# A change to a kernel

A Trainium2 kernel in Tile. Each change is traced through the code before it is run; then its result is given, and at the end why.

## The inputs

From the reference program:

~~~python
D_MODEL = 1024
BATCH = 1
SEQ = 256
DEPTH = 2
CHUNK = 64
N_META = 16
EPS = 1e-6
GLA_HEADS = 4
GLA_DV = D_MODEL // 2 // GLA_HEADS
GLA_DK = GLA_DV // 2
GLA_LOWRANK = 16
GLA_TAU = 16.0
FOX_DH = 64
FOX_HEADS = D_MODEL // 2 // FOX_DH
Q_BLOCK = 128
FORGET_BIAS_INIT = 4.0
D_FF = 128 * (-(-8 * D_MODEL // (3 * 128)))
CONV_W = 3
GLA_WIDTH = GLA_HEADS * GLA_DV
FOX_WIDTH = FOX_HEADS * FOX_DH
MIX_WIDTH = GLA_WIDTH + FOX_WIDTH
IN_SIZES = (GLA_HEADS * GLA_DK, GLA_HEADS * GLA_DK, GLA_WIDTH, GLA_WIDTH, GLA_LOWRANK,
            FOX_WIDTH, FOX_WIDTH, FOX_WIDTH, FOX_HEADS)
N_IN = sum(IN_SIZES)
DEPTH_2 = 1
ATTN_HEADS = 8
ATTN_KV_HEADS = 2
ATTN_HEAD_DIM = 64
Q_PER_KV = ATTN_HEADS // ATTN_KV_HEADS
WINDOW = 128
ATTN_BLOCK = WINDOW
ATTN_WIDTH = ATTN_HEADS * ATTN_HEAD_DIM
KV_WIDTH = ATTN_KV_HEADS * ATTN_HEAD_DIM
HGRN_HEADS = 4
HGRN_KEY_DIM = 128
HGRN_VAL_DIM = 128
HGRN_WIDTH = HGRN_HEADS * HGRN_VAL_DIM
HGRN_KEY_WIDTH = HGRN_HEADS * HGRN_KEY_DIM
def setup_inputs(seed=0):
    out = dict(first_inputs(seed))
    for name, value in second_inputs(seed + 1).items():
        if name != "x":
            out[name + "_2"] = value
    return out
def setup_inputs(seed=0):
    import zlib
    import numpy as np
    out = dict(_drawn_inputs(seed))
    spreads = {}
    factors = {'gla_norm': 2.797,
     'ln1_pre_2': 4.45,
     'ln1_post_2': 8.0,
     'ln2_post_2': 36.013,
     'attn_sinks_2': 21.648,
     'attn_out_norm_2': 5.398,
     'hgrn_lb_2': 8.0,
     'hgrn_out_norm_2': 8.0,
     'b_router_group_2': 3.673,
     'b_router_expert_2': 6.757}
    for name, (base, spread) in spreads.items():
        noise = np.random.default_rng([zlib.crc32(name.encode()), seed]).standard_normal(out[name].shape)
        drawn = base * np.exp(spread * noise) if base else spread * noise
        out[name] = __import__('jax').numpy.asarray(drawn.astype(out[name].dtype))
    for name, factor in factors.items():
        out[name] = (out[name] * factor).astype(out[name].dtype)
    return out
~~~

## The kernel

This version passes the check below. Parts that the changes do not touch are left out, as marked.

~~~python
from contextlib import ExitStack
import concourse.bass as bass
import concourse.tile as tile
from concourse import mybir
from concourse._compat import with_exitstack
F32 = mybir.dt.float32
F32R = mybir.dt.float32r
BF = mybir.dt.bfloat16
I32 = mybir.dt.int32
U32 = mybir.dt.uint32
AF = mybir.ActivationFunctionType
OP = mybir.AluOpType
AX = mybir.AxisListType
PSUM = bass.MemoryType.PSUM
NEG = -1e30
NT = 272
NM = 16
EPS = 1e-6
@with_exitstack
def kernel_body(ctx: ExitStack, tc: tile.TileContext, a: dict, out: bass.AP, dump=None):
    nc = tc.nc
    ctx.enter_context(tc.manual_schedule())
    pe, act, dve, pool, sp = nc.tensor, nc.scalar, nc.vector, nc.gpsimd, nc.sync
    def sb_pool(name, side="left", scope=ctx, **kw):
        return scope.enter_context(tc.tile_pool(name=name, bufs=1, side=side, **kw))
    const = sb_pool("const")
    state = sb_pool("state")
    small = sb_pool("small")
    ring = sb_pool("ring")
    ps_scope = ctx.enter_context(ExitStack())
    ps = ps_scope.enter_context(tc.tile_pool(name="ps", bufs=1, space=PSUM))
    split_scope = ctx.enter_context(ExitStack())
    xp = sb_pool("xp", "right", split_scope)
    split = sb_pool("split", "right", split_scope)
    slots_scope = ctx.enter_context(ExitStack())
    const1 = sb_pool("const1", "right", slots_scope)
    slots = sb_pool("slots", "right", slots_scope)
    def bank(tag, bufs, shape=(128, 512), dtype=F32):
        return ps.tile(list(shape), dtype, name=tag, tag=tag, bufs=bufs)
    def mm_bank(shape=(128, NT)):
        return bank("mm", 2, shape)
    def at_bank(shape=(128, 512)):
        return bank("at", 2, shape)
    def lg_bank(shape=(128, 512)):
        return bank("lg", 2, shape)
    def slot(tag, bufs, dtype=F32, n=NT, name=None):
        return slots.tile([128, n], dtype, name=name or tag, tag=tag, bufs=bufs)
    def sm(shape, name, bufs=2, dtype=F32):
        return small.tile(list(shape), dtype, name=name, tag=name, bufs=bufs)
    RING = 5
    def raw_tile(pl=ring, bufs=RING, tag="raw"):
        return pl.tile([128, 2048], F32, name="raw", tag=tag, bufs=bufs)
    ones = const1.tile([128, NT], BF)
    pool.memset(ones, 1.0)
    jp = const1.tile([128, 128], F32)
    pool.iota(jp, pattern=[[1, 128]], base=0, channel_multiplier=-1, allow_small_or_imprecise_dtypes=True)
    xmeta = raw_tile()[:16, :1024]
    xtok = raw_tile().rearrange("p (i d) -> p i d", i=2)
    def x_load(c):
        for i in range(2):
            cs = slice(c * 512, c * 512 + 512)
            sp.dma_start(xtok[:, i, cs], a["x"][0, i * 128:(i + 1) * 128, cs])
    x_load(0)
    act.dma_start(xmeta, a["meta_tokens"])
    where = {}
    groups = [["attn_norm", "b_alpha"], ["ffn_norm", "gla_norm", "fox_norm", "final_norm", "c_2", "b_ada_2"],
              ["ln1_pre_2", "ln1_post_2", "ln2_pre_2", "ln2_post_2", "attn_out_norm_2", "hgrn_lb_2",
               "hgrn_out_norm_2"]]
    vrow, vcol, nrow, vdma = [], [], [], [[], [], []]
    for g, names in enumerate(groups):
        r = slots.tile([128, NT], F32, name="vrow", tag="tmp", bufs=8)
        n = 0
        for name in names:
            v = a[name].rearrange("(k p) -> k p", p=128) if len(a[name].shape) == 1 else \
                a[name].rearrange("l (k p) -> (l k) p", p=128)
            m = v.shape[0]
            vdma[g].append((r[n:n + m, :128], v))
            where[name] = (g, n, m)
            n += m
        vrow.append(r), nrow.append(n)
        vcol.append(const.tile([128, n], F32, name="vcol%d" % g))
    for o, v in vdma[0]:
        act.dma_start(o, v)
    ready = const.tile([128, 1], F32)
    dve.memset(ready, 0.0)
    act.activation(ready, ready, AF.Copy)
    w_au = const1.tile([16, 2, 256], F32)
    act.dma_start(w_au, a["w_alpha_up"].rearrange("l r c -> r l c"))
    bfor = const.tile([128, 2], F32)
    dve.memset(bfor, 0.0)
    for g in (32, 64, 96):
        act.dma_start(bfor[g:g + 8, :], a["b_forget"].rearrange("l h -> h l"))
    W = {"q": [], "next": 0, "tiles": {}, "from": {}}
    def wsm_load(l, eng):
        wsm = slots.tile([128, 8, 128], F32, name="wsm", tag="wsm", bufs=1)
        (pool if l else dve).memset(wsm, 0.0)
        wl = a["w_in"][l].rearrange("(k p) m -> p k m", p=128)
        eng.dma_start(wsm[:, :, 0:16], wl[:, :, 1536:1552])
        eng.dma_start(wsm[:, :, 32:40], wl[:, :, 3088:3096])
        W["tiles"][l, "sm"] = wsm
    def wsm_copy(l):
        wsm = W["tiles"][l, "sm"]
        for g in (64, 96):
            dve.tensor_copy(wsm[:, :, g:g + 8], wsm[:, :, 32:40])
    ident = const.tile([128, 128], F32)
    dve.tensor_scalar(ident, jp, 0.0, None, op0=OP.is_equal)
    invd = const.tile([128, 1], F32)
    dve.memset(invd, 1.0 / 1024)
    nhalf = const.tile([128, 16], F32)
    dve.memset(nhalf, -0.5)
    def to_cols(g):
        pt = at_bank((128, 128))
        n = nrow[g]
        pe.transpose(pt[:, 0:n], vrow[g][:n, :128], ident[:n, :n])
        act.activation(vcol[g], pt[:, :n], AF.Copy)
    def cols(name):
        g, r0, n = where[name]
        return vcol[g][:, r0:r0 + n]
    def col(name, i):
        return cols(name)[:, i:i + 1]
    def stream_add(key, shape, ap):
        W["q"].append((key, shape, ap))
    def stream_load(pl):
        if W["next"] == len(W["q"]):
            return
        key, shape, ap = W["q"][W["next"]]
        if callable(ap):
            ap = ap()
        t = raw_tile(*pl)
        n = 1
        for s in shape:
            n *= s
        v = t[:, :n]
        if len(shape) == 2:
            v = v.rearrange("p (k m) -> p k m", k=shape[0])
        if W["next"] == 0:
            sp.dma_start(v[:, 0:4, 0:128], ap[:, 0:4, 0:128])
            x_load(1)
            sp.dma_start(v[:, 4:8, 0:128], ap[:, 4:8, 0:128])
            sp.dma_start(v[:, :, 128:256], ap[:, :, 128:256])
        else:
            step = 256 if W["next"] == len(W["q"]) - 1 else shape[-1]
            for c in range(0, shape[-1], step):
                sp.dma_start(v[..., c:c + step], ap[..., c:c + step])
        W["tiles"][key] = v
        W["from"][key] = pl
        W["next"] += 1
    def stream_done(key):
        del W["tiles"][key]
        stream_load(W["from"].pop(key))
    def add_cols(key, w, c0, n=256):
        stream_add(key, (w.shape[0] // 128, n), w[:, c0:c0 + n].rearrange("(k p) m -> p k m", p=128))
    P = {"seq": [], "next": 0, "out": {}, "half": [], "used": 0, "pool": 4, "cap": 1 << 30}
    LA, SPLITS = 3, 4
    def piece_add(key, half):
        P["seq"].append((key, half))
    def piece_high(limit):
        while P["next"] < min(len(P["seq"]), limit, P["cap"]):
# ... lines 159 to 174 left out
            wh = split.tile([128, 8, 128], F32R, name="wh", tag="wh", bufs=SPLITS)[:, :kk]
# ... lines 176 to 179 left out
    def piece_low():
        for i, key, half, kk, srcs, wh in P["half"]:
            wl = split.tile([128, 8, 128], F32R, name="wl", tag="wl", bufs=SPLITS)[:, :kk]
# ... lines 183 to 192 left out
    def piece_take(ahead=LA):
        i = P["used"]
        P["used"] += 1
        piece_high(i + ahead if ahead < LA else i + 1 + LA)
        piece_low()
        return P["out"].pop(i)
    def piece_mm(po, piece, x, ks, tsl, first, last, off=0, late=False):
        wh, wl = piece
        n = len(ks)
        for j, k in enumerate(ks):
            xh, xl = x[k]
            f, e = first and j == 0, last and j == n - 1
            pe.matmul(po, wh[:, k - off], xh[:, tsl], start=f, stop=False)
            pe.matmul(po, wh[:, k - off], xl[:, tsl], start=False, stop=False)
            if not late:
                pe.matmul(po, wl[:, k - off], xh[:, tsl], start=False, stop=e)
        for j, k in enumerate(ks if late else ()):
            pe.matmul(po, wl[:, k - off], x[k][0][:, tsl], start=False, stop=last and j == n - 1)
    IN_TILES = [("fv0", 2576), ("fv1", 2832), ("fq0", 1552), ("fk0", 2064), ("fq1", 1808), ("fk1", 2320),
                ("gk", 256), ("gv0", 512), ("gv1", 768), ("gq", 0), ("gr0", 1024), ("gr1", 1280)]
    w_ada = a["w_ada_2"][0]
    def add_ada(g, k):
        stream_add(("ada", g, k), (2048,), w_ada[k * 128:(k + 1) * 128, g * 2048:(g + 1) * 2048])
# ... lines 216 to 237 left out
            for g, (k0, kn) in enumerate(((0, 8), (8, 8), (16, 6))):
                if l == 1 and j * 3 + g < 8:
                    add_ada(2, j * 3 + g)
                add_cols((l, "d", j, g), a["w_down"][l][k0 * 128:(k0 + kn) * 128], j * 256)
                piece_add((l, "d", j, g), 0), piece_add((l, "d", j, g), 1)
    w_in2, w_out2 = a["w_in_2"][0], a["w_out_2"][0]
    for j in (5, 6, 2, 0, 1, 3, 4, 7, 8, 9, 10):
        add_cols((2, "i", j), w_in2, j * 256)
        if j == 1:
            for m in range(4):
                piece_add((2, "q", m), 0)
        elif j != 0:
            piece_add((2, "i", j), 0), piece_add((2, "i", j), 1)
    for j in range(4):
        stream_add((2, "o", j), (2, 1024), w_out2[j * 256:(j + 1) * 256].rearrange("(k p) m -> p k m", p=128))
        piece_add((2, "o", j), 0), piece_add((2, "o", j), 1)
    FIXED, WIDE = 8, 12
    GROUPS = [(x, x + 1) for x in range(0, FIXED, 2)]
    for n, x in enumerate(range(WIDE, 32, 4)):
        GROUPS.append(tuple(range(x, x + 4)))
        if FIXED + 2 * n < WIDE:
            GROUPS.append((FIXED + 2 * n, FIXED + 2 * n + 1))
    def expert_src(n, x):
        w = a["w_exp_%s_2" % n][0]
        if x < FIXED:
            return w[x].rearrange("(k p) m -> p k m", p=128)
        def src():
            e = nc.values_load(W["order"][0:1, x - FIXED:x - FIXED + 1], engines=[mybir.EngineType.SP], min_val=FIXED,
                               max_val=31)
            return w.rearrange("e (k p) m -> e p k m", p=128)[bass.ds(e, 1)].rearrange("e p k m -> (e p) k m")
        return src
    for group in GROUPS:
        for n in ("gate", "up", "down"):
            for x in group:
                stream_add((3, n, x), (8, 256) if n != "down" else (2, 1024), expert_src(n, x))
    R1 = (ring, RING)
    for i in range(RING - 2):
        stream_load(R1)
        if i == 0:
            wsm_load(0, sp)
        if i == 1:
            for o, v in vdma[1] + vdma[2]:
                sp.dma_start(o, v)
    hT = state.tile([128, 8, NT], F32)
    def xslot(tag):
        return xp.tile([128, NT], F32R, name=tag, tag=tag, bufs=8)
    def split_x(src, g, n=NT):
        xh, xl = xslot("xh"), xslot("xl")
        act.activation(xh[:, :n], src, AF.Copy, scale=g)
        dve.scalar_tensor_tensor(xl[:, :n], src, g, xh[:, :n].bitcast(F32), op0=OP.mult, op1=OP.subtract)
        return xh, xl
    def sq_acc(acc, src, first):
        if first:
            act.activation(acc, src, AF.Square)
        else:
            sq = slot("tmp", 8)[:, :acc.shape[1]]
            act.activation(sq, src, AF.Square)
            dve.tensor_tensor(acc, acc, sq, op=OP.add)
    def rms_cols(acc, n):
        offs = [0, 128, n - 128] if n > 256 else [0, 128]
        m = len(offs)
        pm = at_bank((128, m))
        for i, o in enumerate(offs):
            pe.matmul(pm[:, i:i + 1], acc[:, o:o + 128], invd, start=True, stop=True)
        xx, r3 = sm((128, 3), "xx"), sm((128, 3), "r3")
        dve.tensor_scalar(xx[:, :m], pm, EPS, None, op0=OP.add)
        pool.tensor_tensor(r3[:, :m], xx[:, :m], nhalf[:, :m], op=OP.pow)
        return r3, offs
    def spread(r3, offs, n, pl=None):
        pr = at_bank((128, n))
        for i, o in enumerate(offs):
            pe.transpose(pr[:, o:o + 128], r3[:, i:i + 1].to_broadcast([128, 128]), ident)
        rbc = (pl or slots).tile([128, NT], F32, name="rbc", tag="rbc", bufs=1 if pl else 2)
        act.activation(rbc[:, :n], pr, AF.Copy)
        return rbc
    warm = at_bank((128, NT))
    for _ in range(16):
        pe.matmul(warm, ones[:, 0:128], ones, start=True, stop=True)
    to_cols(0)
    acc = slot("acc", 2)
    ALL = slice(0, NT)
    xs = []
    pts = []
    def x_copy(k):
        if k % 2:
            act.activation(hT[:, k], pts[k], AF.Copy)
        else:
            dve.tensor_copy(hT[:, k], pts[k])
    key, half = P["seq"][0]
    v = W["tiles"][key][:, :, 0:128]
    wh = split.tile([128, 8, 128], F32R, name="wh", tag="wh", bufs=SPLITS)
    P["half"].append((0, key, half, 8, [(slice(0, 128), v)], wh))
    P["next"] = 1
    for k in range(8):
# ... lines 332 to 336 left out
        xh, xl = xslot("xh"), xslot("xl")
        g = col("attn_norm", k)
        act.activation(xh, pt, AF.Copy, scale=g)
        dve.scalar_tensor_tensor(xl, pt, g, xh.bitcast(F32), op0=OP.mult, op1=OP.subtract)
# ... lines 341 to 344 left out
        if k in (2, 3):
            x_copy(k - 2)
    piece_low()
    piece_high(2)
    for k in range(2, 8):
        x_copy(k)
    piece_low()
    wsm_copy(0)
    for _ in range(2):
        stream_load(R1)
    def squares():
        for g in range(2):
            sq = slots.tile([128, 4, NT], F32, name="sq", tag=("fvt", "gvt")[g], bufs=1)
            act.activation(sq, hT[:, 4 * g:4 * g + 4], AF.Square)
            ac = slot("tmp", 8) if g else acc
            dve.tensor_reduce(ac, sq.rearrange("p k t -> p t k"), axis=AX.X, op=OP.add)
        dve.tensor_tensor(acc, acc, ac, op=OP.add)
    identb = const.tile([128, 128], BF)
    before = const.tile([128, 128], BF)
    onesb = const.tile([128, 128], BF)
    cmask = const1.tile([128, 128], BF)
    eqs = const1.tile([128, 4, 8], F32)
    nsel = const1.tile([128, 8, 128], BF)
    reset = const1.tile([128, NT], BF)
    cb = const1.tile([128, NT], BF)
    ccol = const1.tile([128, 4, 88], F32)
    ccolf = ccol.rearrange("p a b -> p (a b)")
    hgla = const.tile([128, 8], F32)
    def conv_col(l, j, c):
        o = (l * 3 + j) * 44 + c
        return ccolf[:, o:o + 1]
    def conv_bias(l, c):
        o = 264 + l * 44 + c
        return ccolf[:, o:o + 1]
    modT = const.tile([128, 48], F32)
    gains = const.tile([128, 4, 8], F32)
    shp = const.tile([128, 8, 2, 2], F32R)
    lt = const.tile([128, 5, 4], F32)
    sink = const.tile([128, 2, 8], F32)
    hgain = const.tile([128, 4], F32)
    crep = const1.tile([128, 8, 32], F32)
    ada_ps = {}
    def late_setup():
        to_cols(1), to_cols(2)
        pool.memset(reset, 1.0)
        pool.memset(reset[:, 0:1], 0.0)
        pool.memset(reset[:, 16:272:64], 0.0)
        pool.memset(cb, 0.0)
        iq = eqs[:, 3]
        pool.iota(iq, pattern=[[1, 8]], base=0, channel_multiplier=-1, allow_small_or_imprecise_dtypes=True)
        yield
        dve.tensor_scalar(identb, jp, 0.0, None, op0=OP.is_equal)
        dve.tensor_scalar(before, jp, 0.0, None, op0=OP.is_gt)
        pool.memset(onesb, 1.0)
        dve.tensor_scalar(cmask, jp, 0.0, NEG, op0=OP.is_gt, op1=OP.mult)
        for i in range(3):
            dve.tensor_scalar(eqs[:, i], iq, -32.0 * (i + 1), -1.0, op0=OP.is_equal, op1=OP.mult)
        yield
        dve.tensor_tensor(eqs[:, 0], eqs[:, 0], eqs[:, 1], op=OP.add)
        dve.tensor_tensor(eqs[:, 0], eqs[:, 0], eqs[:, 2], op=OP.add)
        dve.tensor_copy(nsel, eqs[:, 0, :, None].to_broadcast([128, 8, 128]))
        yield
    def later_setup():
        crow = slots.tile([88, 4, 128], F32, name="crow", tag="gob", bufs=2)
        cw = a["conv_w"].rearrange("l j (c p) -> (l j c) p", p=128)
        for i in range(3):
            sp.dma_start(crow[:, i], cw[i * 88:(i + 1) * 88])
        sp.dma_start(sink[:, 0], a["attn_sinks_2"].to_broadcast([128, 8]))
        sp.dma_start(crow[:, 3], a["conv_b"].rearrange("l (c p) -> (l c) p", p=128))
        for _ in range(3):
            yield
        pt = at_bank((128, 4, 88))
        for i in range(4):
            pe.transpose(pt[:, i], crow[:, i], ident[:88, :88])
        act.activation(ccol, pt, AF.Copy)
        yield
        dve.tensor_scalar(hgla, cols("gla_norm"), 0.5, None, op0=OP.mult)
        lbr = cols("hgrn_lb_2")
        dve.tensor_tensor(lt[:, 0], lbr[:, 0:4], lbr[:, 4:8], op=OP.max)
        dve.tensor_tensor(lt[:, 1], lbr[:, 0:4], lt[:, 0], op=OP.subtract)
        dve.tensor_tensor(lt[:, 2], lbr[:, 4:8], lt[:, 0], op=OP.subtract)
        yield
        th = sm((128, 8), "silu_c")
        act.activation(th, cols("c_2"), AF.Exp, scale=-1.0)
        act.activation(lt[:, 1:3], lt[:, 1:3], AF.Exp)
        yield
        dve.tensor_scalar(th, th, 1.0, None, op0=OP.add)
        dve.reciprocal(th, th)
        dve.tensor_tensor(th, th, cols("c_2"), op=OP.mult)
        dve.tensor_copy(crep, th[:, :, None].to_broadcast([128, 8, 32]))
        yield
# ... lines 436 to 442 left out
    def ada_step(g, k):
        if k == 0:
            ada_ps[g] = bank("o0", 1)
        w = W["tiles"][("ada", g, k)]
        for b in range(4):
            pe.matmul(ada_ps[g][32 * b:32 * b + 32, :], crep[:, k], w[:, b * 512:(b + 1) * 512],
                      start=k == 0, stop=k == 7, skip_group_check=True)
        stream_done(("ada", g, k))
        if k == 7:
            ada_ps[g, "m"] = slots.tile([128, 512], F32, name="mods", tag="osq", bufs=1)
            act.activation(ada_ps[g, "m"], ada_ps[g], AF.Copy)
    def ada_end(g):
        m = ada_ps[g, "m"]
        pt = at_bank((128, 4, 128))
        for s_ in range(4):
            pe.transpose(pt[:, s_], m[:, s_ * 128:(s_ + 1) * 128], ident)
        dve.tensor_tensor(modT[:, g * 16:(g + 1) * 16].rearrange("p (b s) -> p s b", b=4), pt[:, :, 0:128:32],
                          cols("b_ada_2")[:, g * 16:(g + 1) * 16].rearrange("p (b s) -> p s b", b=4), op=OP.add)
    def mod(i):
        return modT[:, i * 8:(i + 1) * 8]
# ... lines 463 to 465 left out
    def at(d, fn, *args, first=False):
        q = later.setdefault(now[0] + d, [])
        q.insert(0 if first else len(q), (fn, args))
    def tick(fill=True):
        now[0] += 1
        if fill:
            piece_high(P["used"] + 1 + LA)
        for fn, args in later.pop(now[0], []):
            fn(*args)
        if fill:
            piece_low()
    def flush():
        while later:
            tick(False)
    def pump(n=1):
        for _ in range(n):
            for g in list(live):
                try:
                    next(g)
                except StopIteration:
                    live.remove(g)
    def token_major(tag, chunks, meta_bank=at_bank):
        vt = slots.tile([128, 2, 512], F32, name=tag, tag=tag, bufs=1)
        vm = slots.tile([16, 512], F32, name=tag + "m", tag=tag + "m", bufs=1)
# ... lines 490 to 503 left out
    for l in range(2):
# ... lines 505 to 507 left out
        def fox_v():
            while "B" not in qkv:
                yield
            qkv["fvt"] = token_major("fvt", qkv["fv"], lg_bank)
            yield
        def fox():
            fvt, fvm = qkv["fvt"]
            o_t = [bank("o%d" % i, 1, (128, 8, 64)) for i in range(2)]
            den = [slots.tile([128, 8], F32, name="den", tag="den%d" % i, bufs=1) for i in range(3)]
# ... lines 517 to 534 left out
            def turn(j, i):
                for p in range(2):
# ... lines 537 to 543 left out
                    pT = slots.tile([128, 384], F32, name="pT", tag="pT", bufs=3)
# ... lines 545 to 547 left out
            def pv(j, i):
                for p in range(2):
                    h = 2 * j + p
                    pT = st.pop((h, i))
                    hs = slice(h * 64, h * 64 + 64)
                    pe.matmul(o_t[i][:, h], pT[:16, 0:128], fvm[:, hs], start=True, stop=False)
                    for b in range(i + 1):
                        pe.matmul(o_t[i][:, h], pT[:, 128 + b * 128:256 + b * 128], fvt[:, b, hs],
                                  start=False, stop=b == i)
            def norm(i):
                n = 16 if i == 2 else 128
                o = o_t[i]
                sq = slots.tile([128, 512], F32, name="osq", tag="osq", bufs=1)
                act.activation(sq[:n], o.rearrange("p a b -> p (a b)"), AF.Square)
                f = slots.tile([128, 4, 8], F32, name="nf", tag="nf", bufs=2)
# ... lines 563 to 570 left out
            def norm2(i, n, o, f):
                obs[i] = slots.tile([128, 8, 64], F32, name="ob", tag="ob", bufs=3)
                dve.tensor_tensor(obs[i][:n], o, f[:n, 3, :, None].to_broadcast([n, 8, 64]), op=OP.mult)
            lgs = []
            o_t.append(None)
            def meta1():
# ... lines 577 to 584 left out
                e = slots.tile([16, 8, 16], F32, name="em", tag="em", bufs=1)
# ... lines 586 to 592 left out
            def meta2(e):
                pt = at_bank((16, 8, 16))
                for h in range(8):
                    pe.transpose(pt[:, h], e[:, h], ident[:16, :16])
                pm = slots.tile([16, 8, 16], F32, name="pm", tag="pm", bufs=1)
                act.activation(pm, pt, AF.Copy)
                return pm
            def meta3(pm):
                o_t[2] = lg_bank((16, 8, 64))
                for h in range(8):
                    pe.matmul(o_t[2][:, h], pm[:, h], fvm[:, h * 64:h * 64 + 64], start=True, stop=True)
            todo = [(j, i) for j in range(4) for i in (0, 1)]
            nf = {}
            def meta():
                em = meta1()
                yield
                yield
                pm = meta2(em)
                yield
                meta3(pm)
                nf[2] = norm(2)
                yield
                yield
                yield
                norm2(2, *nf[2])
            for s in range(len(todo) + 8):
# ... lines 619 to 634 left out
                if s >= len(todo) + 6:
                    while obs[2] is None:
                        yield
                    for c in (0, 1) if s == len(todo) + 6 else (2, 3):
# ... lines 639 to 643 left out
                        mh, ml = slot("big", 44, F32R), slot("big", 44, F32R)
                        g = col("fox_norm", l * 4 + c)
                        act.activation(mh, pt, AF.Copy, scale=g)
                        dve.scalar_tensor_tensor(ml, pt, g, mh.bitcast(F32), op0=OP.mult, op1=OP.subtract)
                        mix[4 + c] = (mh, ml)
                yield
        def gla_k():
            Bc = qkv["B"]
            dB = [slot("big", 44, name="dB") for _ in range(2)]
            dec = slots.tile([128, 2, 4], F32, name="dec", tag="dec", bufs=2)
# ... lines 654 to 667 left out
            kdm = slots.tile([16, 256], F32, name="kdm", tag="osqm", bufs=1)
# ... lines 669 to 680 left out
        def gla_s():
# ... lines 682 to 686 left out
            S = [slot("big", 44, name="S")[:, :256].rearrange("p (a b) -> p a b", a=2) for c in range(5)]
# ... lines 688 to 706 left out
        def gla_o():
# ... lines 708 to 711 left out
            for par in range(2):
# ... lines 713 to 722 left out
                sq = slots.tile([128, 512], F32, name="osq", tag="osq", bufs=1)
                sqm = slots.tile([16, 256], F32, name="osqm", tag="osqm", bufs=1)
                act.activation(sq, po.rearrange("p a b c -> p (a b c)"), AF.Square)
                act.activation(sqm, pm.rearrange("p a b -> p (a b)"), AF.Square)
                ob = slots.tile([128, 4, 128], F32, name="gob", tag="gob", bufs=2)
                obm = slots.tile([16, 2, 128], F32, name="gobm", tag="obm", bufs=2)
                dve.tensor_copy(ob, po.rearrange("p a b c -> p (a b) c"))
                act.copy(obm, pm)
                f = slots.tile([128, 2, 6], F32, name="gf", tag="gf", bufs=2)
# ... lines 732 to 743 left out
        def gla_out(c):
            ob, obm = qkv["gob"][c % 2]
            pt = at_bank((128, NT))
            pe.transpose(pt[:, 0:16], obm[:, c // 2], ident[:16, :16])
            for i in range(2):
                pe.transpose(pt[:, 16 + i * 128:144 + i * 128], ob[:, i * 2 + c // 2], ident)
            t = slot("tmp", 8)
            dve.scalar_tensor_tensor(t, pt, hgla[:, l * 4 + c:l * 4 + c + 1], qkv["gr"][c], op0=OP.mult, op1=OP.mult)
            mh, ml = slot("big", 44, F32R), slot("big", 44, F32R)
            act.activation(mh, t, AF.Copy)
            at(1, lambda: dve.tensor_tensor(ml, t, mh.bitcast(F32), op=OP.subtract))
            mix[c] = (mh, ml)
        pj = {}
        def narrow():
            ps_ = at_bank((128, NT))
            piece_mm(ps_, piece_take(), xs, range(8), ALL, True, True)
            return ps_
# ... lines 761 to 763 left out
        zz = slots.tile([128, 3, NT], F32, name="zz", tag="gvt", bufs=1)
        ez = slots.tile([128, 3, NT], F32, name="ez", tag="fvt", bufs=1)
        def log_gates():
            gates = slot("big", 44, name="gates")
            dve.tensor_tensor(gates, psm, pj["rbc"], op=OP.mult)
            yield
            act.activation(zz[:, 2], gates, AF.Identity, bias=bfor[:, l:l + 1])
            for p in range(2):
                pz = at_bank((128, NT))
                pe.matmul(pz, w_au[:, l, p * 128:(p + 1) * 128], gates[:16], start=True, stop=True)
                act.activation(zz[:, p], pz, AF.Identity, bias=col("b_alpha", l * 2 + p))
            act.activation(ez, zz, AF.Abs)
            yield
            act.activation(ez, ez, AF.Exp, scale=-1.0)
            yield
            act.activation(ez, ez, AF.Ln, bias=1.0)
            yield
            dve.scalar_tensor_tensor(zz, zz, 0.0, ez, op0=OP.min, op1=OP.subtract)
            yield
            cs = slot("big", 44, name="cs")
            dve.tensor_tensor_scan(cs, ones, zz[:, 2], 0.0, op0=OP.mult, op1=OP.add)
            Bc = [slot("big", 44, name="Bc") for _ in range(2)]
            for p in range(2):
                dve.tensor_tensor_scan(Bc[p], reset, zz[:, p], 0.0, op0=OP.mult, op1=OP.add)
            qkv["B"] = Bc
            yield
            p1 = slot("tmp", 8, BF, name="p1")
            dve.tensor_copy(p1, cs)
            dve.tensor_copy(cb[32:40], p1[32:40])
            dve.tensor_tensor(cs, cs, p1, op=OP.subtract)
            yield
            p2 = slot("tmp", 8, BF, name="p2")
            dve.tensor_copy(p2, cs)
            dve.tensor_copy(cb[64:72], p2[64:72])
            dve.tensor_tensor(cs, cs, p2, op=OP.subtract)
            dve.tensor_copy(cb[96:104], cs[96:104])
            qkv["cb"] = 1
            yield
        def gr_out(t):
            th = slot("tmp", 8, name="th")
            act.activation(th, t, AF.Tanh, scale=0.5)
            at(1, gr_out2, t, th)
        def gr_out2(t, th):
            dve.scalar_tensor_tensor(t, th, 1.0, t, op0=OP.add, op1=OP.mult)
            qkv["grn"] = qkv.get("grn", 0) + 1
        def gla_outs():
            for c in range(4):
                while "gob" not in qkv or qkv.get("grn", 0) <= c:
                    yield
                gla_out(c)
                yield
        def in_out(n, po, t):
            if n[1] == "q":
                dve.scalar_tensor_tensor(t, po, 0.125, pj["rbc"], op0=OP.mult, op1=OP.mult)
            else:
                dve.tensor_tensor(t, po, pj["rbc"], op=OP.mult)
            if n[:2] == "gr":
                gr_out(t)
        u = 0
        for n, _ in IN_TILES:
            for half in range(2):
                tick()
                po = mm_bank() if u > (0 if l else 1) else lg_bank((128, NT))
                piece = piece_take()
                if l == 0 and u == 0:
                    piece_mm(po, piece, xs, range(8), ALL, True, True, late=True)
                    squares()
                else:
                    piece_mm(po, piece, xs, range(4), ALL, True, False)
                    if u >= (9 if l else 4):
                        pump()
                    piece_mm(po, piece, xs, range(4, 8), ALL, False, True)
                    if l == 0 and u == 2:
                        r3, offs = rms_cols(acc, NT)
                if u == (0 if l else 2):
                    if l == 0:
                        psm = narrow()
                    pj["rbc"] = spread(r3, offs, NT)
                    live.append(log_gates())
                if l == 0 and u == 3:
                    live.append(late_setup())
                if l == 0 and u == 12:
                    live.append(later_setup())
                t = slot("big", 44, name="pj")
                at(1 if l else max(1, 3 - u), in_out, n, po, t, first=l or u > 2)
                qkv.setdefault(n[:2], []).append(t)
                pump()
                for m, g in (("fv1", fox_v), ("fk0", fox), ("gk", gla_k), ("gv1", gla_s), ("gq", gla_o)):
                    if (n, half) == (m, 1):
                        at(2, lambda g=g: live.append(g()))
                u += 1
        live.append(gla_outs())
        NN = NT - T0
        TT = slice(T0, NT)
        acc = slot("acc", 2)
        xn = [None] * 8
        def out_1(m, po):
            dve.tensor_tensor(hT[:, m, T0:], hT[:, m, T0:], po, op=OP.add)
            xh, xl = xslot("xh"), xslot("xl")
            g = col("ffn_norm", l * 8 + m)
            act.activation(xh[:, :NN], hT[:, m, T0:], AF.Copy, scale=g)
            sq = acc if m == 0 else slot("tmp", 8)
            act.activation(sq[:, :NN], hT[:, m, T0:], AF.Square)
            xn[m] = xh, xl
            at(1, out_2, m, xh, xl, g, sq)
        def out_2(m, xh, xl, g, sq):
            dve.scalar_tensor_tensor(xl[:, :NN], hT[:, m, T0:], g, xh[:, :NN].bitcast(F32), op0=OP.mult,
                                     op1=OP.subtract)
            if m:
                dve.tensor_tensor(acc[:, :NN], acc[:, :NN], sq[:, :NN], op=OP.add)
        pos = {}
        for j, half in ((0, 0), (1, 0), (0, 1), (1, 1), (2, 0), (2, 1), (3, 0), (3, 1)):
            tick()
            ks = (0, 1, 2, 3) if half else (4, 5, 6, 7)
            while any(mix[k] is None for k in ks):
                pump()
                tick()
            piece = [w.rearrange("p (a b) c -> p a (b c)", b=2) for w in piece_take()]
            for h in range(2):
                m = 2 * j + h
# ... lines 884 to 892 left out
        NO = NN - D0
# ... lines 894 to 896 left out
        def conv_1(po, c, st):
            if c < 22 and c % 2 == 0:
                n = "fvt" if (c // 2) % 2 else "gvt"
                st["cv"] = slots.tile([128, 4, NT], F32, name="cv", tag=n, bufs=1)
            hs = slot("tmp", 8, name="hs")
            dve.tensor_tensor(hs[:, :NN], po, fl["rbc"][:, :NN], op=OP.mult)
            t = st["cv"][:, (c // 22) * 2 + c % 2, :NO]
            act.activation(t, hs[:, D0:NN], AF.Identity, bias=conv_bias(l, c), scale=conv_col(l, 2, c))
            st[c] = t
            at(1, conv_2, hs, t, c, st)
        def conv_2(hs, t, c, st):
            for j in (1, 0):
                s = 2 - j
                if D0:
                    o, i = t, hs[:, D0 - s:NN - s]
                else:
                    o, i = t[:, s:], hs[:, 0:NO - s]
                dve.scalar_tensor_tensor(o, i, conv_col(l, j, c), o, op0=OP.mult, op1=OP.add)
            if c >= 22:
                at(1, conv_3, t, c, st)
        def conv_3(t, c, st):
            act.activation(t, t, AF.Silu)
            at(1, conv_4, t, c, st)
        def conv_4(g, c, st):
            u = st.pop(c - 22)
            dve.tensor_tensor(u, u, g, op=OP.mult)
            mh, ml = slot("big", 44, F32R), slot("big", 44, F32R)
            act.activation(mh[:, :NO], u, AF.Copy)
            hid.append((mh, ml))
            at(1, lambda: dve.tensor_tensor(ml[:, :NO], u, mh[:, :NO].bitcast(F32), op=OP.subtract))
# ... lines 927 to 953 left out
        else:
            acc2 = slot("acc", 2)
            dve.scalar_tensor_tensor(gains[:, 0], mod(1), 1.0, cols("ln1_pre_2"), op0=OP.add, op1=OP.mult)
            dve.tensor_tensor(gains[:, 0], gains[:, 0], cols("final_norm"), op=OP.mult)
            dve.tensor_copy(shp[:, :, 0], mod(0)[:, :, None].to_broadcast([128, 8, 2]))
            dve.tensor_tensor(shp[:, :, 1], mod(0)[:, :, None].to_broadcast([128, 8, 2]),
                              shp[:, :, 0].bitcast(F32), op=OP.subtract)
        def down_1(m, po):
            dve.tensor_tensor(hT[:, m, D1:], hT[:, m, D1:], po, op=OP.add)
            xh, xl = xslot("xh"), xslot("xl")
            if l == 0:
                g, n, src = col("attn_norm", 8 + m), NT, hT[:, m]
            else:
                g, n, src = gains[:, 0, m:m + 1], 256, hT[:, m, 16:]
# ... lines 968 to 973 left out
            if l == 1:
                sq.append(acc2 if m == 0 else slot("tmp", 8))
                act.activation(sq[1][:, :NO], src, AF.Square, scale=col("final_norm", m))
            at(1, down_2, m, xh, xl, g, n, src, sq)
        def down_2(m, xh, xl, g, n, src, sq):
            dve.scalar_tensor_tensor(xl[:, :n], src, g, xh[:, :n].bitcast(F32), op0=OP.mult, op1=OP.subtract)
            if m:
                for s_, ac in zip(sq, (acc, acc2)):
                    dve.tensor_tensor(ac[:, :NO], ac[:, :NO], s_[:, :NO], op=OP.add)
# ... lines 983 to 995 left out
    if dump is not None and dump.shape[0] == 8:
        for k in range(8):
            sp.dma_start(dump[k], hT[:, k, 16:])
        return
    A2, B2 = slice(0, 256), slice(256, 257)
# ... lines 1001 to 1018 left out
    SHARED = [(ring2, 1, "shared%d" % i) for i in range(8)]
# ... lines 1020 to 1022 left out
    def c1(tag, bufs, shape=(256,), dtype=F32):
        return t2.tile([128] + list(shape), dtype, name=tag, tag=tag, bufs=bufs)
    turns = {}
    def ct():
        i = turns["ct"] = turns.get("ct", -1) + 1
        return sh[6][:, i % 5 * 257:i % 5 * 257 + 257]
    def pj():
        i = turns["pj"] = turns.get("pj", -1) + 1
        return sh[6][:, 1536 + i % 2 * 256:1792 + i % 2 * 256]
    Q4 = {"f": 0, "hb": 1, "lf": 2, "eb": 3, "emb": 4, "ke0": 5, "ke1": 0, "q": 1, "S0": 2, "S1": 3, "S2": 4, "S3": 5}
    def q4(name):
        i = Q4[name]
        return sh[i // 2][:, i % 2 * 1024:i % 2 * 1024 + 1024].rearrange("p (a b) -> p a b", a=4)
# ... lines 1036 to 1038 left out
    it = keep.tile([128, 2, 64], F32, name="it")
# ... lines 1040 to 1046 left out
    def w2k(name):
        return c1("w2k", 4, (512,), F32)
    def setup2():
# ... lines 1050 to 1089 left out
        for q in range(2):
            for k in range(4 * q, 4 * q + 4):
                act.activation(hT[:, k, 16:], hT[:, k, 16:], AF.Copy, scale=col("final_norm", k))
            yield
            for i in range(2):
# ... lines 1095 to 1107 left out
    H = {}
    def gates():
        F = H["F"]
        B, LF, EB, EMB = [q4(n) for n in ("hb", "lf", "eb", "emb")]
# ... lines 1112 to 1161 left out
    def head(h):
# ... lines 1163 to 1176 left out
        S = q4("S%d" % h).rearrange("p a b -> p (a b)")[:, :896].rearrange("p (c b) -> p c b", c=7)
# ... lines 1178 to 1271 left out
        def pv(i, j):
            pT = st.pop((i, j))
            for g in range(2):
                for b in range(i + 1):
                    pe.matmul(po[i][:, 4 * g + j], pT[:, g, b], sv[:, b, 64 * g:64 * g + 64], start=b == 0, stop=b == i)
# ... lines 1277 to 1312 left out
    def swa_out(c):
        pt = at_bank((128, 256))
        for i in range(2):
            pe.transpose(pt[:, i * 128:(i + 1) * 128], H["on"][i][:, c * 128:(c + 1) * 128], ident)
        if c < 1:
            mh, ml = [c1("mx", 2, (256,), F32R) for _ in range(2)]
        else:
            mh, ml = xslot("xh"), xslot("xl")
        g = col("attn_out_norm_2", c)
        act.activation(mh[:, A2], pt, AF.Copy, scale=g)
        dve.scalar_tensor_tensor(ml[:, A2], pt, g, mh[:, A2].bitcast(F32), op0=OP.mult, op1=OP.subtract)
        mix2[c] = (mh, ml)
    rb = {}
    def silu2(th, t, dst, kind, h):
        dve.scalar_tensor_tensor(dst, th[:, A2], 1.0, t[:, A2], op0=OP.add, op1=OP.mult)
        if kind == "h":
            dve.scalar_tensor_tensor(dst, dst, 0.5, H["EB"][:, h], op0=OP.mult, op1=OP.mult)
        H[kind, h, "done"] = 1
        if (kind, h) == ("g", 3):
            stream_load(SHARED[6])
    def proj_out(kind, h, po):
# ... lines 1334 to 1339 left out
        if kind == "f":
            if "F" not in H:
                H["F"] = q4("f")
            F = H["F"][:, h]
# ... lines 1344 to 1373 left out
    def values(vT):
        pt = at_bank((128, 2, 128))
        for i in range(2):
            pe.transpose(pt[:, i], vT[:, i * 128:(i + 1) * 128], ident)
        H["sv"] = sh[7][:, 1536:1792].rearrange("p (a b) -> p a b", a=2)
        act.activation(H["sv"], pt, AF.Copy)
# ... lines 1380 to 1402 left out
    def out_mm(k, i, piece, ds=(0, 1)):
        wh, wl = [w.rearrange("p (d a) b -> p d (a b)", d=2) for w in piece]
        mh, ml = mix2[k]
        ti = slice(i * 128, (i + 1) * 128)
        for x, w in ((mh, wh), (mh, wl), (ml, wh)):
            for d in ds:
                pe.matmul(pm[i][d], x[:, ti], w[:, d], start=k == 0 and x is mh and w is wh,
                          stop=k == 7 and x is ml, skip_group_check=True)
# ... lines 1411 to 1431 left out
    lgt = keep.tile([128, 2, 64], F32, name="lgt")
# ... lines 1433 to 1439 left out
    def mean_sq(i, d, c, src):
        sq = c1("sq", 2, (512,)).rearrange("p (a b) -> p a b", a=4)
        act.activation(sq, src, AF.Square, accum_out=ss[:, i, c + d:c + d + 1])
    def post_r(i, c, first):
        if first:
            dve.tensor_scalar(ss[:, i, c:c + 1], ss[:, i, c:c + 1], 1024 * EPS, None, op0=OP.add)
            return
        dve.tensor_scalar(ss[:, i, c + 2:c + 3], ss[:, i, c:c + 1], ss[:, i, c + 1:c + 2], 1.0 / 1024, op0=OP.add,
                          op1=OP.mult)
        pool.tensor_tensor(ss[:, i, c + 3:c + 4], ss[:, i, c + 2:c + 3], nhalf[:, :1], op=OP.pow)
    def sq_1(i, d):
        mean_sq(i, d, 0, pm[i][d].rearrange("p (a b) -> p a b", a=4))
    def gain_1(i, d):
        tt[i, d] = w2k("tt")
        dve.tensor_tensor(tt[i, d], pm[i][d], arow[:, 4 * d:4 * d + 4].rearrange("p a b -> p (a b)"), op=OP.mult)
    def sum_2(i, d):
        xd = xv[:, i, 4 * d:4 * d + 4]
        dve.scalar_tensor_tensor(xd, tt[i, d].rearrange("p (a b) -> p a b", a=4), ss[:, i, 3:4], xd, op0=OP.mult,
                                 op1=OP.add)
    def sq_2(i, d):
        mean_sq(i, d, 4, xv[:, i, 4 * d:4 * d + 4])
    def post_3(i, d, eng):
        pt = at_bank((128, 4, 128))
        for c in range(4):
            pe.transpose(pt[:, c], xv[:, i, 4 * d + c], ident)
        o = x3T[:, 4 * d:4 * d + 4, i * 128:(i + 1) * 128]
        if eng is act:
            act.activation(o, pt, AF.Copy)
        else:
            dve.tensor_copy(o, pt)
    def post_4(i):
        for k in range(8):
            for h in range(2):
                t = i * 128 + h * 64
                pe.matmul(pl[i][64 * h:64 * h + 64], x3T[:, k, t:t + 64], wrg[:, k], start=k == 0, stop=k == 7,
                          skip_group_check=True)
# ... lines 1476 to 1495 left out
    def held(i, *ds):
        for n, piece in enumerate(pieces):
            out_mm(4 + n, i, piece, ds)
# ... lines 1499 to 1509 left out
    x3T = sb_pool("t2e", "left", t2l_scope).tile([128, 8, 256], F32, name="x3T")
# ... lines 1511 to 1525 left out
    def keep_warm(n, w):
        for _ in range(n):
            pe.matmul(w, before, onesb, start=True, stop=True)
# ... lines 1529 to 1539 left out
    if dump is not None and dump.shape[0] == 2:
        for i in range(2):
            sp.dma_start(dump[i].rearrange("p (k d) -> p k d", k=8), xv[:, i])
        return
    t2l_scope.close()
# ... lines 1545 to 1548 left out
    p3 = ctx.enter_context(tc.tile_pool(name="p3", bufs=1, space=PSUM))
    def c3(tag, bufs, shape, dtype=F32):
        return t3.tile([128] + list(shape), dtype, name=tag, tag=tag, bufs=bufs)
    def b3(tag, bufs, shape=(512,)):
        return p3.tile([128] + list(shape), F32, name=tag, tag=tag, bufs=bufs)
    PQ, PR, XG, PT, WS, YG = {}, {}, {}, {}, {}, {}
# ... lines 1555 to 1575 left out
    def gather(p, q, tag="g"):
        pg = b3(tag, 2 if tag == "dn" else 1, (4, 128))
        for c in range(4):
            for i in range(2):
                pe.matmul(pg[:, c], xv[:, i, 4 * q + c], PR[p][:, i], start=i == 0, stop=i == 1)
        for c in range(4):
            k = 4 * q + c
            g, bb = gains[:, 2, k:k + 1], mod(3)[:, k:k + 1]
            if c % 2:
                dve.tensor_scalar(XG[p][:, k], pg[:, c], g, bb, op0=OP.mult, op1=OP.add)
            else:
                act.activation(XG[p][:, k], pg[:, c], AF.Identity, bias=bb, scale=g)
# ... lines 1588 to 1622 left out
    def down_1(sg):
        pt = b3("dn", 2, (2, 128))
        for f in range(2):
            pe.transpose(pt[:, f], sg[:, f * 128:(f + 1) * 128], ident)
        hm = c3("hm", 1, (2, 128))
        dve.tensor_copy(hm, pt)
        return hm
# ... lines 1630 to 1633 left out
        def products(pd, group, c0, c1):
            for f in range(2):
                for s in group:
                    r = slice(m * s, m * s + m)
                    pe.matmul(pd[r], hm[:, f, r], W["tiles"][3, "down", GROUPS[p][s]][:, f, c0:c1], start=f == 0,
                              stop=f == 1, skip_group_check=True)
        def parts(pd, c0, c1):
            act.activation(yh[:, c0:c1], pd, AF.Copy, scale=WS[p])
            dve.scalar_tensor_tensor(yl[:, c0:c1], pd, WS[p], yh[:, c0:c1].bitcast(F32), op0=OP.mult, op1=OP.subtract)
# ... lines 1643 to 1663 left out
    LAST = len(GROUPS) - 1
    def scatter(p, some=range(4), q=None):
        for c in some:
            i, d = c // 2, c % 2
            if q is not None and d != q // 2:
                continue
            r = slice(0, 512) if q is None else slice(q % 2 * 256, q % 2 * 256 + 256)
            for n, part in enumerate(YG[p]):
                pe.matmul(y[i][d][:, r], PT[p][:, i * 128:(i + 1) * 128], part[:, d * 512 + r.start:d * 512 + r.stop],
                          start=p == 0 and n == 0, stop=p == LAST and n == 1, skip_group_check=True)
# ... lines 1674 to 1688 left out
    NV = 32 - FIXED
# ... lines 1690 to 1694 left out
    def ranks(step):
        sq_ = [128, NV, NV]
        cmp = t3.tile(sq_, F32, name="cmp", tag="yh" if step else "yl", bufs=1) if step < 2 else W["cmp"]
# ... lines 1698 to 1725 left out
    def over_both(o, hot, v):
        for j in range(2):
            dve.tensor_tensor(t4[:, j], hot[:, j], v[:, j, :, None].to_broadcast([128, 2, 32]), op=OP.mult)
        dve.tensor_tensor(o, t4[:, 0], t4[:, 1], op=OP.add)
    def two_parts(c, w):
        dve.tensor_copy(w2[:, :, c, 0], w[:, :, c])
        dve.tensor_tensor(w2[:, :, c, 1], w[:, :, c], w2[:, :, c, 0].bitcast(F32), op=OP.subtract)
# ... lines 1733 to 1755 left out
    def most_over(mx):
        pt = b3("g", 1, (128,))
        pe.transpose(pt[0:1, :], mx, ident)
        dve.tensor_reduce(over[0:1], pt[0:1, :], axis=AX.X, op=OP.max)
    def dense():
# ... lines 1761 to 1766 left out
        for i in range(2):
            h2T = t3.tile([128, 8, 128], F32, name="h2T", tag="xg%d" % (1 - LAST % 2), bufs=1)
            for k in range(8):
                z = t3.tile([128, 128], F32, name="z", tag="sg", bufs=1)
# ... lines 1771 to 1774 left out
            with tc.For_i(0, 32, 1) as e:
# ... lines 1776 to 1779 left out
                for n, c0 in (("gate", 0), ("up", 256)):
                    for f in range(2):
                        w = wf_[:, f].rearrange("p (a b) -> p a b", a=4)
                        src = a["w_exp_%s_2" % n][0].rearrange("e (k p) m -> e p k m", p=128)
                        src = src[bass.ds(e, 1), :, 4 * f:4 * f + 4, :]
                        sp.dma_start(w, src.rearrange("e p k m -> (e p) k m"))
                        for k in range(4):
                            pe.matmul(pg[:, c0:c0 + 256], h2T[:, 4 * f + k], w[:, k], start=f == 0 and k == 0,
                                      stop=f == 1 and k == 3, skip_group_check=True)
                wd = [wf_[:, f] for f in range(2)]
                for f in range(2):
                    src = a["w_exp_down_2"][0][bass.ds(e, 1), f * 128:(f + 1) * 128, :]
                    sp.dma_start(wd[f], src.rearrange("e p m -> (e p) m"))
                sg = c3("sg", 1, (256,))
                act.activation(sg, pg[:, 0:256], AF.Silu)
# ... lines 1795 to 1804 left out
    def last_sq(i, d):
        if "fin" not in W:
            W["fin"], W["res"] = [raw_tile(*R1).rearrange("p (d m) -> p d m", d=4) for _ in range(2)]
        act.activation(W["fin"][:, 2 * i + d], y[i][d], AF.Square, accum_out=ss[:, i, d:d + 1])
    def last_gain(i, d):
        tt[i, d] = W["res"][:, 2 * i + d].rearrange("p (a b) -> p a b", a=4)
        dve.tensor_tensor(tt[i, d], y[i][d].rearrange("p (a b) -> p a b", a=4), gbrow[:, 4 * d:4 * d + 4], op=OP.mult)
    def last_sum(i, d, eng):
        xd = xv[:, i, 4 * d:4 * d + 4]
        if eng is pool:
            act.activation(tt[i, d], tt[i, d], AF.Copy, scale=ss[:, i, 3:4])
            pool.tensor_tensor(tt[i, d], tt[i, d], xd, op=OP.add)
        else:
            dve.scalar_tensor_tensor(tt[i, d], tt[i, d], ss[:, i, 3:4], xd, op0=OP.mult, op1=OP.add)
        o = out[0, i * 128:(i + 1) * 128, d * 512:(d + 1) * 512].rearrange("p (a b) -> p a b", a=4)
        (act if d else sp).dma_start(o, tt[i, d])
    for p in range(len(GROUPS)):
        if p == LAST:
# ... lines 1823 to 1825 left out
            gbrow = t3.tile([128, 8, 128], F32, name="gbrow", tag="xg%d" % (1 - p % 2), bufs=1)
# ... lines 1827 to 1863 left out
_INS = ["x", "meta_tokens", "attn_norm", "w_in", "w_alpha_up", "b_alpha", "b_forget", "gla_norm", "fox_norm", "w_out",
        "ffn_norm", "w_up", "conv_w", "conv_b", "w_down", "final_norm", "c_2", "ln1_pre_2", "ln1_post_2", "ln2_pre_2",
        "ln2_post_2", "w_ada_2", "b_ada_2", "w_in_2", "attn_sinks_2", "attn_out_norm_2", "hgrn_lb_2",
        "hgrn_out_norm_2", "w_out_2", "w_router_group_2", "b_router_group_2", "w_router_expert_2",
        "b_router_expert_2", "w_exp_gate_2", "w_exp_up_2", "w_exp_down_2"]
def kernel(**inputs):
# ... lines 1870 to 1874 left out
    for name in _INS:
        v = np.ascontiguousarray(inputs[name])
        arrays[f"in_{name}_dram"] = v
        aps[name] = nc.dram_tensor(f"in_{name}_dram", v.shape, mybir.dt.from_np(v.dtype), kind="ExternalInput").ap()
    out = nc.dram_tensor("out_0_dram", (1, 256, 1024), F32, kind="ExternalOutput").ap()
# ... lines 1880 to 1884 left out
~~~

## The check

Each version is built for the chip and then run in the instruction-level simulator with its race detector on. The run must end, and the outputs must be finite and agree with the reference within bounds. A version can fail by a data race, a semaphore race, a deadlock, NaN or inf, wrong values, a read of memory that it has not written, or a refusal by the build. The simulator fills memory that was never written with NaN and refuses most reads of bytes that still belong to an earlier tile. Tile gives a tile its slot at its first write; tiles of one tag take their slots in the order in which the code first writes them, while other ready work may be reordered; a deadlock over slots is found when the kernel is built.

## Change 1, to the kernel above

~~~diff
--- before.py
+++ after.py
@@ -63,7 +63,7 @@
     x_load(0)
     act.dma_start(xmeta, a["meta_tokens"])
     where = {}
-    groups = [["attn_norm", "b_alpha"], ["ffn_norm", "gla_norm", "fox_norm", "final_norm", "c_2", "b_ada_2"],
+    groups = [["attn_norm"], ["b_alpha", "ffn_norm", "gla_norm", "fox_norm", "final_norm", "c_2", "b_ada_2"],
               ["ln1_pre_2", "ln1_post_2", "ln2_pre_2", "ln2_post_2", "attn_out_norm_2", "hgrn_lb_2",
                "hgrn_out_norm_2"]]
     vrow, vcol, nrow, vdma = [], [], [], [[], [], []]
@@ -85,11 +85,8 @@
     dve.memset(ready, 0.0)
     act.activation(ready, ready, AF.Copy)
     w_au = const1.tile([16, 2, 256], F32)
-    act.dma_start(w_au, a["w_alpha_up"].rearrange("l r c -> r l c"))
     bfor = const.tile([128, 2], F32)
     dve.memset(bfor, 0.0)
-    for g in (32, 64, 96):
-        act.dma_start(bfor[g:g + 8, :], a["b_forget"].rearrange("l h -> h l"))
     W = {"q": [], "next": 0, "tiles": {}, "from": {}}
     def wsm_load(l, eng):
         wsm = slots.tile([128, 8, 128], F32, name="wsm", tag="wsm", bufs=1)
@@ -278,6 +275,9 @@
         if i == 1:
             for o, v in vdma[1] + vdma[2]:
                 sp.dma_start(o, v)
+            sp.dma_start(w_au, a["w_alpha_up"].rearrange("l r c -> r l c"))
+            for g in (32, 64, 96):
+                sp.dma_start(bfor[g:g + 8, :], a["b_forget"].rearrange("l h -> h l"))
     hT = state.tile([128, 8, NT], F32)
     def xslot(tag):
         return xp.tile([128, NT], F32R, name=tag, tag=tag, bufs=8)
~~~

### Trace

1. Hunks in order.
   - Hunk 1 moves `b_alpha` from `groups[0]` to the head of `groups[1]`. This touches `where`, `vrow[0..1]` (tag `tmp`), `vcol[0..1]` (pool `const`), `nrow` and `vdma`.
   - Hunk 2 drops the Activation-queue loads of `w_au` (`[16, 2, 256]`) and `bfor` (partitions 32, 64, 96, eight rows each).
   - Hunk 3 re-adds those loads on the `sp` queue in the `RING - 2` loop at `i == 1`, after `vdma[1] + vdma[2]`.

2. Shapes of the moved group. `b_alpha` is 2 layers of 256, hence 4 rows. `groups[0]` now holds `attn_norm` alone, 16 rows. `groups[1]` holds 4 + 16 + 8 + 8 + 8 + 8 + 48 = 100 rows, with `hgla` `[128, 8]` matching 8 for `gla_norm` and `modT` `[128, 48]` matching 48 for `b_ada_2`. Do 100 rows fit? The row tile has 128 partitions, and `pt = at_bank((128, 128))` takes `pt[:, 0:n]` with n = 100. `ident[:n, :n]` is in range. The offsets come from `where[name] = (g, n, m)`, so every `cols` call follows the move. The shape question ends at `r[n:n + m, :128]`.

3. Operand legality of the moved loads. `sp.dma_start(w_au, ...)` is F32 to F32, with neither cast nor accumulate, which the Trainium skill's DMA page ties to GpSimd; a plain copy may go out from SP. `bfor` slices start at partitions 32, 64 and 96 and take a two-column transposed read from DRAM, as before. The element-wise descriptors are few.

4. Ordering of `bfor`. `dve.memset(bfor, 0.0)` is still written before the three loads in program order, so the tracker orders the write after the memset. The reader is `bias=bfor[:, l:l + 1]` in `log_gates`, created at u == 2, long after the `i == 1` trip. `w_au` is likewise loaded before `pe.matmul(pz, w_au[:, l, ...], gates[:16], ...)`. Both loads precede their readers in code order, so the semaphores are generated for them.

5. Who writes `vcol[1]`, and when? The writer is `to_cols`, by `act.activation(vcol[g], pt[:, :n], AF.Copy)`. `to_cols(0)` is called right after the `warm` matmuls. `to_cols(1), to_cols(2)` is called in the first segment of `late_setup`, a generator. Its body runs only at `next`. Before the change, `col("b_alpha", ...)` read `vcol[0]`; now it reads `vcol[1][:, 0:4]`.

6. First trips with l == 0.
   - u = 0 and u = 1: the `u == 2` test fails, so `log_gates` is not live.
   - u = 2: `psm = narrow()`, `pj["rbc"] = spread(...)`, then `live.append(log_gates())`. The closing `pump()` runs the first segment: `dve.tensor_tensor(gates, psm, pj["rbc"], op=OP.mult)`, then `yield`.
   - u = 3: `if u >= (9 if l else 4): pump()` does not fire, since 3 < 4. Then `live.append(late_setup())` puts it behind `log_gates`. The closing `pump()` walks `for g in list(live)`, in that order.

7. Inside that pump at u = 3, is the write of `vcol[1]` issued before the read? `log_gates` resumes first, and its second segment issues `act.activation(zz[:, p], pz, AF.Identity, bias=col("b_alpha", l * 2 + p))` for p = 0 and 1, reading columns 0 and 1 of `vcol[1]`. Only after it yields does `late_setup` begin and run `to_cols(1)`. So the read is first in code order. Dependencies are taken from that order: the later copy into `vcol[1]` waits for the read, and nothing makes the read wait for the copy. Both also sit on the Activation engine, whose queue the Trainium skill gives as strict FIFO.

8. Could an earlier write exist? `const.tile([128, n], F32, name="vcol%d" % g)` has no memset, and the only printed writer is `to_cols`. `tick` calls `later` entries, not generators, and no printed call steps `late_setup` sooner. The read therefore meets a tile with no first write: no bytes of it were ever written.

9. Remaining users of group 1: `ffn_norm` in `out_1`, `gla_norm` in `later_setup` (appended at u = 12), `fox_norm`, `final_norm`, `c_2` and `b_ada_2`. All come after u = 3. The l == 1 read of `b_alpha` columns 2 and 3 also comes after `to_cols(1)`. Only the l == 0 read is early.

10. Weighing. The moved DMA loads stand up, as do the row counts. The reordered `b_alpha` read is certain on every schedule, since it follows from the order of `live`. The forecast is that the version fails when `log_gates` reads `vcol[1]` as its bias before `to_cols(1)` has written it. NaN spreading through `zz` would be a consequence, met after the unwritten read itself.

Verdict before the run: it reads memory that it has not written, or goes out of bounds (chance of passing: 3 in 100).

### Result

The version read memory that it had not written, or went out of bounds.

~~~text
RuntimeError: Attempt to read data for sbuf tensor vcol1_96 (id: 13) accessed memory that's uninitialized
~~~

## Trying a fix

Step 7 found this fault: `vcol1_96` in the message is `vcol[1]`, whose bias columns `log_gates` reads before `to_cols(1)`. The suffix 96 is not step 2's column count. Putting `late_setup` ahead of `log_gates` in `live` at u = 3 supplies the missing write and leaves `groups` as changed.

~~~diff
--- before.py
+++ after.py
@@ -842,5 +842,5 @@
                     live.append(log_gates())
                 if l == 0 and u == 3:
-                    live.append(late_setup())
+                    live.insert(0, late_setup())
                 if l == 0 and u == 12:
                     live.append(later_setup())
~~~

The closing `pump()` at u = 3 now runs `to_cols(1)` before the second segment of `log_gates`, so the bias read follows a tracked write. The two extra users of the `at` tag merely move ahead of `pz`; each is released by its Activation copy, so two buffers suffice. Later segments of `late_setup` also come first, with no dependence on `log_gates`. The remaining risk is a second fault in the moved SP loads, which looks small. Chance of passing: 88 in 100.

The patched version passed the check.

The run confirms that the reordered `live` ends the unwritten read, and that the moved loads pass beside it; the patched version was not run on a chip. The patch cures the fault and keeps the whole change. It gives up some freedom: the first gate products now queue behind `to_cols(2)` too, which they do not need. Appending `late_setup()` before `log_gates()` at u = 2 would also put the write first, but that was not run: `psm`, not yet read there, would still hold one of the two `at` buffers when `to_cols(1)` asks for one.

## Why change 1 failed

The rule, from the check and the message, is that a bias read like this one must follow a write of its bytes. Tile takes dependencies from program order, so a write that the code issues later waits for the read and cannot supply it.

In the original kernel `b_alpha` was in group 0, filled by `to_cols(0)` after the `warm` matmuls, so the order of `live` did not matter to it. A chip would be harmed too, since the code puts the first-layer gate bias read ahead of the load's transposed copy, so it gets whatever SBUF holds (not run).

The trace in hindsight. Step 7 decided it, on the order of `live` at u = 3; step 8 rightly found no earlier writer. The recount gives 4 + 16 + 8 + 8 + 8 + 8 + 48 = 100 rows, as step 2 says. Step 10's NaN in `zz` was offered only as a consequence, and the message stops at the read. The patched version passes with the loads of `w_au` and `bfor` still on `sp`, which bears out steps 3 and 4 in the simulator. Step 8 went by the printed writers alone; the message bears out that no left-out line had written those bytes sooner.

To carry over. When a value is moved from one batch-loaded table to another, find the call that fills the new table and check that it is issued before the value's first reader, stepping the generators in the order of their list.
